# A change to a kernel

A Trainium2 kernel in raw Bass. Each change is traced through the code before it is run; then its result is given, and at the end why.

## The inputs

From the reference program:

~~~python
D_MODEL = 1024
BATCH = 1
SEQ = 1024
DEPTH = 1
MEM_LEN = 256
RW_HEADS = 8
RW_HEAD_DIM = 64
RW_WIDTH = RW_HEADS * RW_HEAD_DIM
DECAY_LORA = 64
AAA_LORA = 64
GATE_LORA = 128
RW_COLS = 3 * RW_WIDTH + DECAY_LORA + AAA_LORA + GATE_LORA
GN_EPS = 64e-5
ML_HEADS = 4
ML_HEAD_DIM = 128
ML_WIDTH = ML_HEADS * ML_HEAD_DIM
ML_CONV = 4
ML_CHUNK = 64
ML_COLS = 4 * ML_WIDTH + 2 * ML_HEADS
ML_NORM_EPS = 1e-6
IN_COLS = RW_COLS + ML_COLS + 2 * D_MODEL
D_FF = 2816
FFN_HALF = 0.5
XA_HEADS = 4
XA_HEAD_DIM = D_MODEL // XA_HEADS
NORM_EPS = 1e-5
kernel_name = "hybrid_rwkv7_mlstm_macaron_memxattn"
~~~

The reference program's inputs, by name, type and shape:

~~~text
x: float32 [1, 1024, 1024]
mem: float32 [1, 256, 1024]
ffn1_norm: float32 [1, 1024]
ffn1_w_gate: float32 [1, 1024, 2816]
ffn1_w_up: float32 [1, 1024, 2816]
ffn1_w_down: float32 [1, 2816, 1024]
mix_norm: float32 [1, 1024]
w_in: float32 [1, 1024, 5896]
rw_mu: float32 [1, 1792]
rw_w0: float32 [1, 512]
rw_w2: float32 [1, 64, 512]
rw_a0: float32 [1, 512]
rw_a2: float32 [1, 64, 512]
rw_g2: float32 [1, 128, 512]
rw_k_k: float32 [1, 512]
rw_k_a: float32 [1, 512]
rw_r_k: float32 [1, 8, 64]
rw_gn_w: float32 [1, 512]
rw_gn_b: float32 [1, 512]
ml_conv_w: float32 [1, 4, 1024]
ml_conv_b: float32 [1, 1024]
ml_i_b: float32 [1, 4]
ml_f_b: float32 [1, 4]
ml_norm: float32 [1, 512]
w_up_rw: float32 [1, 512, 1024]
w_up_ml: float32 [1, 512, 1024]
w_out: float32 [1, 1024, 1024]
xa_norm: float32 [1, 1024]
mem_norm: float32 [1, 1024]
xa_wq: float32 [1, 1024, 1024]
xa_wkv: float32 [1, 1024, 2048]
xa_wo: float32 [1, 1024, 1024]
ffn2_norm: float32 [1, 1024]
ffn2_w_gate: float32 [1, 1024, 2816]
ffn2_w_up: float32 [1, 1024, 2816]
ffn2_w_down: float32 [1, 2816, 1024]
final_norm: float32 [1024]
~~~

## The kernel

This version passes the check below. Parts that the changes do not touch are left out, as marked.

~~~python
from contextlib import ExitStack, nullcontext
import numpy as np
import concourse.bass as bass
from concourse import mybir
P = 128
D = 1024
T = 1024
KD = D // P
HALF = 512
NHALF = T // HALF
MEM = 256
FF = 2816
FFC = FF // P
FF_PARTS = (8, 8, 6)
SEG = 128
NSEG = T // SEG
NH = 8
HD = 64
RC = 4
# ... lines 20 to 23 left out
LEVELS = 7
DEC = SEG + 1
# ... lines 26 to 37 left out
C_ID, C_ONES, C_HONES, C_LOW, C_UP, C_UPEQ, C_LEV = (n * P for n in range(7))
C_ADD = C_LEV + LEVELS * P
# ... lines 40 to 57 left out
        self.next = 0
        assert len(self.where) == self.n
    def sig(self, name):
        assert self.names[self.next % self.n] == name, (name, self.names[self.next % self.n])
        self.next += 1
        return self.sem, 1
    def at(self, name, it):
        return self.sem, (it + 1) * self.n + self.where[name]
# ... lines 66 to 79 stand in the diff
B_DVE = ["dS", "S", "yc", "ve", "g1", "g2", "g3", "y1"]
B_POOL = ["bvb", "ysq", "y2", "y3", "y4"]
M_PE = ["kT", "vT", "S", "num", "dC", "yT"]
M_ACT = ["E", "nm", "ktok", "vtok", "D", "aden", "lnv", "rsv"]
M_DVE = ["P", "qe", "dmax", "rec", "hm", "st", "mv", "ve", "C", "g1", "g2", "g3", "yn", "y1"]
M_POOL = ["arg", "kw", "zg", "dec"]
XP_PE, XP_ACT, XP_DVE = ["S"], ["q", "e"], ["mx", "nmx", "r", "p"]
XO_PE, XO_ACT, XO_DVE = ["T", "O"], ["pt", "hi"], ["lo"]
ROWS_SEQ, ROWS_ACT, FINAL_SEQ = 11, 2, 53
def layer_kernel(nc, a, out):
# ... lines 90 to 106 left out
    def place(group, after, name, shape, dt=F32):
        at = top.get(group, top[after] if after else base)
# ... lines 109 to 132 left out
    def inside(first, byte, name, shape, dt=F32):
        at = top[first] + byte
# ... lines 135 to 151 left out
    dec, cum, Pp, Pi = (place("mix", "small", n, [P, RC, DEC]) for n in ("dec", "cum", "Pp", "Pi"))
    hend, pend = (place("mix", "small", n, [P, RC, 1]) for n in ("hend", "pend"))
# ... lines 154 to 156 left out
    kk, ksq, rkb, ssc, rinv, nw, ga, kmod, alpha, beta, kap, rho, gout, bv, atok, btok, ktok, vtok, W1m = (
        mix(n) for n in ("kk", "ksq", "rkb", "ssc", "rinv", "nw", "ga", "kmod", "alpha", "beta", "kap", "rho", "gout",
                         "bv", "atok", "btok", "ktok", "vtok", "W1m"))
    gu, kka = rkb, nw
    Am, Bm, Mv, Mu, Uf = (mix(n, (P, NH, SEG)) for n in ("Am", "Bm", "Mv", "Mu", "Uf"))
    Ar, Ur, Tr, Wr, Qr = (mix(n, (P, NH, SEG), F32R) for n in ("Ar", "Ur", "Tr", "Wr", "Qr"))
    AL = mix("AL", (P, 2, NH, SEG), F32R)
    Zm, Un = mix("Zm", (P, NH, HD)), mix("Un", (P, NH, HD))
    St, S0s = mix("St", (P, RC, HD)), mix("S0s", (P, RC, HD))
# ... lines 166 to 200 left out
    G = [nc.alloc_psum_tensor(f"G{n}", [P, NHALF, HALF], F32) for n in range(4)]
    def flat(ap):
        return ap.rearrange("p a b -> p (a b)")
    def con(col, n=P, rows=P):
        return cst[0:rows, col:col + n]
    def v1(name, k=0):
        return vec[:, VCOL[name] + k:VCOL[name] + k + 1]
    def vbc(name, width):
        return vec[:, VCOL[name]:VCOL[name] + RC].unsqueeze(2).to_broadcast([P, RC, width])
# ... lines 210 to 254 left out
    f_pe, f_act, f_dve, f_pool = (Steps(sem(n), x) for n, x in (
        ("f_pe", F_PE), ("f_act", F_ACT), ("f_dve", F_DVE), ("f_pool", F_POOL)))
    b_pe, b_act, b_dve, b_pool = (Steps(sem(n), x) for n, x in (
        ("b_pe", B_PE), ("b_act", B_ACT), ("b_dve", B_DVE), ("b_pool", B_POOL)))
    m_pe, m_act, m_dve, m_pool = (Steps(sem(n), x) for n, x in (
        ("m_pe", M_PE), ("m_act", M_ACT), ("m_dve", M_DVE), ("m_pool", M_POOL)))
# ... lines 261 to 264 left out
    ACT_STEPS = (nsq_act, nh_act, mh_act, sp_act, mg_act, l_act, f_act, b_act, m_act, xp_act, xo_act)
    DVE_STEPS = (nsq_dve, nh_dve, mh_dve, rp_dve, cv_dve, sp_dve, mg_dve, f_dve, b_dve, m_dve, xp_dve, xo_dve)
    PE_STEPS = (l_pe, f_pe, b_pe, m_pe, xp_pe, xo_pe)
    POOL_STEPS = (l_pool, f_pool, b_pool, m_pool)
    MIX_FREE, MIX_READY, MIX_DONE = 1, 2, 3
    stream = []
    for f in (1, 2):
# ... lines 272 to 275 left out
        first = 0
        for part, c_ in enumerate(FF_PARTS):
            stream.append(([f"wg{f}", f"wu{f}"], c_, 8, first))
            stream.append(([f"wd{f}_{part}"], KD, c_, 0))
            first += c_
    def runs():
        u = 0
        for names, n, tiles, first in stream:
            yield names, n, tiles, first, u
# ... lines 285 to 318 left out
    def bank_act(n):
        return G[n % 2]
    def bank_dve(n):
        return G[2 + n % 2]
    @block.sync
    def _(sp):
        def segment(ap, i):
# ... lines 326 to 332 stand in the diff
                sp.dma_start(ab[:], rows_d[0:2, :, cols].unsqueeze(0).to_broadcast([P, 2, MH, SEG])).then_inc(rows_in, 16)
                sp.dma_start(tk[:], rows_d[2:4, :, cols].rearrange("k h t -> t k h"),
                             allow_slow_non_contiguous=True).then_inc(rows_in, 16)
            if back:
                sp.wait_ge(*m_dve.at("y1", i - 1))
                sp.dma_start(segment(y_d[RC:KD], i - 1), myo[:]).then_inc(ym_out, 16)
            if front:
                sp.dma_start(zm[:], segment(zml_d, i)).then_inc(zm_in, 16)
        def mixers_io():
            sp.wait_ge(phase_end, 3 * MIX_FREE)
            for k, row in enumerate((arow, erow, grow, mrow)):
                sp.dma_start(rows_d[k], row[:]).then_inc(rows_out, 16)
            sp.wait_ge(rows_out, 4 * 16)
            pipelined(sp, iteration)
            sp.wait_ge(phase_end, 3 * MIX_DONE)
        for names, n, tiles, first, u0 in runs():
            w, m = tiles * P, len(names)
            def load(k, name, idx, u):
                sp.wait_ge(split_made, u + (credit - 1))
                sp.dma_start(raw[:, k, 0:w], a[name][idx]).then_inc(raw_in[k], 16)
# ... lines 353 to 355 left out
            with loop(sp, n // rounds) as i:
                for r in range(rounds):
                    for j, name in enumerate(names):
                        o = r * m + j
                        load((u0 + o) % 2, name, i * rounds + (r + first), i * (rounds * m) + (u0 + o))
    @block.gpsimd
    def _(pool):
# ... lines 363 to 366 left out
        tt = nc.gpsimd.tensor_tensor
        def copies(col, n=NH):
            return con(col).unsqueeze(1).to_broadcast([P, n, P])
# ... lines 370 to 374 left out
        def iteration(i, front, back, more=True):
            F, B, M = f_pool, b_pool, m_pool
            j = i - 1
            def output():
                pool.wait_ge(*b_dve.at("y1", j))
                tt(Ys[:], Ys[:], vbc("rw_gn_w", SEG), ALU.mult).then_inc(*B.sig("y2"))
                pool.wait_ge(*B.at("y2", j))
                tt(Ys[:], Ys[:], bvb[:], ALU.add).then_inc(*B.sig("y3"))
                pool.wait_ge(*B.at("y3", j))
                pool.wait_ge(yr_out, i * 16)
                tt(yo[:], Ys[:], gout[:], ALU.mult).then_inc(*B.sig("y4"))
            if back:
                tt(bvb[:], bv[:], vbc("rw_gn_b", SEG), ALU.add).then_inc(*B.sig("bvb"))
            if front:
                pool.wait_ge(rows_in, i * 32 + 32)
                tt(ab[:, 0], ab[:, 0], copies(C_ADD, MH), ALU.add).then_inc(*M.sig("arg"))
                pool.wait_ge(*f_dve.at("kmod", i))
# ... lines 392 to 394 left out
                pool.wait_ge(*f_act.at("Pi", i))
                tt(kap[:], kmod[:], Pi[:, :, 1:DEC], ALU.mult).then_inc(*F.sig("kap"))
                pool.wait_ge(*b_pe.at("Y", j))
                tt(rho[:], zs[:, 0:4, :], Pp[:, :, 1:DEC], ALU.mult).then_inc(*F.sig("rho"))
            if back:
                pool.wait_ge(*b_dve.at("yc", j))
                tt(ysq[:], Ys[:], Ys[:], ALU.mult).then_inc(*B.sig("ysq"))
# ... lines 402 to 405 left out
            tt(kw[:], mktok[:], Db[:, :, SEG - 1:SEG].to_broadcast([P, MH, SEG]), ALU.mult).then_inc(*M.sig("kw"))
            pool.wait_ge(zm_in, i * 16 + 16)
            tt(zm[:, 12:16, :], zm[:, 12:16, :], vbc("ml_norm", SEG), ALU.mult).then_inc(*M.sig("zg"))
            for n in range(1, MASKED + 1):
                for e, x in enumerate(SETS):
                    if n == 1:
                        pool.wait_ge(*f_dve.at(f"A{x}", i))
                    else:
                        pool.wait_ge(*f_pe.at(f"A0{x}" if n == 2 else f"W{n - 2}{x}", i))
# ... lines 415 to 418 left out
            tt(CN[:], CN[:], Eb[:, :, SEG - 1:SEG].to_broadcast([P, MH, SEG + 1]), ALU.mult).then_inc(*M.sig("dec"))
            if back:
# ... lines 421 to 425 left out
        for names, n, tiles, first, u0 in runs():
            w, total = tiles * P, n * len(names)
            def split(k, u, turn):
                pool.wait_ge(unit_used, u + (credit - 1))
                pool.wait_ge(raw_in[k], turn * 16)
                nc.gpsimd.tensor_tensor(whi[:, k, 0:w], raw[:, k, 0:w], zero[:].to_broadcast([P, w]),
# ... lines 432 to 444 left out
    def _(pe):
# ... lines 446 to 454 left out
        def product(bank, k, tiles, hi, lo, chunk_ready=None):
# ... lines 456 to 473 left out
        def pairs(n, first, body):
            if first:
# ... lines 476 to 481 left out
        def gemm(n, by, tiles=8, hi=hhi, lo=hlo, chunk_ready=None, after_first=None):
            count = c.act if by == "act" else c.dve
            def body(i, first):
                for r in range(min(n, 2)):
# ... lines 486 to 488 left out
                    product(bank, (c.unit + r) % 2, range(tiles), hi, lo,
                            chunk_ready if first and r == 0 else None).then_inc(unit_used, 1)
                    if first and r == 0 and after_first:
# ... lines 492 to 508 left out
        def ffn(nt):
            for part, n in enumerate(FF_PARTS):
                def body(i, first):
                    for r in range(2):
                        act_bank(i * 2 + (c.act + r))
                        unit_ready(i * 4 + (c.unit + 2 * r))
                        product(bank_act(c.act + r), (c.unit + 2 * r) % 2, range(KD), hhi, hlo,
                                norm_chunk if first and r == 0 else None).then_inc(unit_used, 1)
                        if first and r == 0:
# ... lines 518 to 528 left out
        def ahead(i):
            pe.wait_ge(*f_dve.at("Q", i - 1))
            pe.wait_ge(*l_act.at("ad", i))
            for r in range(RC):
                nc.tensor.matmul(G[1][:, 0, r * P:(r + 1) * P], loraw[0:HD, 0, r * P:(r + 1) * P], lora[0:HD, :],
                                 start=True, stop=True)
                last = nc.tensor.matmul(G[1][:, 1, r * P:(r + 1) * P], loraw[HD:P, 0, r * P:(r + 1) * P],
                                        lora[HD:P, :], start=True, stop=True)
            last.then_inc(*l_pe.sig("lora"))
        def iteration(i, front, back, more=True):
            F, B, M = f_pe, b_pe, m_pe
            j = i - 1
            g0, g1, g2, m0, m1 = G[0], G[1], G[2], G[3][:, 0, :], G[3][:, 1, :]
            heads = [(e * RC + r, e, r, slice(e * HD, (e + 1) * HD)) for r in range(RC) for e in range(2)]
# ... lines 543 to 546 left out
            def gram(left, right, dst):
                for n, e, r, rows in heads:
                    last = nc.tensor.matmul(dst[:, e, r * P:(r + 1) * P], left[rows, r, :], right[rows, r, :],
                                            start=True, stop=True)
                return last
# ... lines 552 to 556 left out
            def pair(h):
                return G[3][:, h // 2, h % 2 * (SEG + 1):(h % 2 + 1) * (SEG + 1)]
            def stay_awake(bank, n):
                for _ in range(n):
                    nc.tensor.matmul(bank, idr[:, 0:P], idr[:], start=True, stop=True)
            if front:
                stay_awake(g0[:, 1, :], 6)
                pe.wait_ge(*f_act.at("Zc", i - 1))
                pe.wait_ge(*l_pool.at("sq", i))
                nc.tensor.matmul(g0[:, 0, :], con(C_HONES), flat(ksq[:]), start=True, stop=True).then_inc(*F.sig("ss"))
# ... lines 567 to 595 stand in the diff
                last.then_inc(*B.sig("dS"))
            if front:
                pe.wait_ge(*l_act.at("ta", i))
                pe.wait_ge(*f_pool.at("rkb", i))
                nc.tensor.matmul(g0[:, 1, :], con(C_HONES), flat(rkb[:]), start=True,
# ... lines 601 to 606 stand in the diff
                turn(g0[:, 0, :], alpha).then_inc(*F.sig("aT"))
                pe.wait_ge(*b_dve.at("dS", j))
                pe.wait_ge(*f_dve.at("Q", i - 1))
                turn(g1[:, 1, :], zs[:, 8:12, :]).then_inc(*F.sig("vT"))
                pe.wait_ge(*f_dve.at("bv", i))
                turn(g0[:, 1, :], beta).then_inc(*F.sig("bT"))
                pe.wait_ge(*f_pool.at("kap", i))
                turn(g1[:, 0, :], kap).then_inc(*F.sig("kT"))
            if back:
                pe.wait_ge(*b_act.at("Y1", j))
                nc.tensor.matmul(g2[:, 0, :], con(C_HONES), flat(Ys[:]), start=True, stop=True).then_inc(*B.sig("mean"))
# ... lines 618 to 625 stand in the diff
            if not front:
                return
            pe.wait_ge(*m_act.at("ktok", i))
            for h in range(MH):
                last = nc.tensor.matmul(m0[:, h * SEG:(h + 1) * SEG], zm[:, MH + h, :], zm[:, h, :], start=True, stop=True)
            last.then_inc(*M.sig("S"))
            def four(dst, e, left, right):
                for n in range(e * RC, (e + 1) * RC):
                    last = nc.tensor.matmul(dst[:, e, n % RC * P:(n % RC + 1) * P], left[:, n, :], right(n),
                                            start=True, stop=True)
                return last
            stay_awake(g2[:, 0, :], 3)
            for e, x in enumerate(SETS):
# ... lines 639 to 648 stand in the diff
                    pe.wait_ge(*m_dve.at("qe", i))
                    for h in range(MH):
                        nc.tensor.matmul(pair(h), Pb[:, h, :], mvx[:, h, :], start=True, stop=False)
                        last = nc.tensor.matmul(pair(h), qe[:, h, :], CN[:, h, :], start=False, stop=True)
                    last.then_inc(*M.sig("num"))
                elif n == 3:
                    pe.wait_ge(*m_pool.at("kw", i))
                    pe.wait_ge(*m_dve.at("hm", i))
                    for h in range(MH):
                        last = nc.tensor.matmul(pair(h), kw[:, h, :], mvx[:, h, :], start=True, stop=True)
                    last.then_inc(*M.sig("dC"))
                elif n == 4:
# ... lines 661 to 668 stand in the diff
                    if n <= MASKED:
                        pe.wait_ge(*f_pool.at(f"am{n}{x}", i))
                    elif n == MASKED + 1:
# ... lines 672 to 681 stand in the diff
                mlstm(n)
                pe.wait_ge(*f_act.at(f"Tc{n}b", i))
                four(g0, 1, Tr, lambda n: Wr[:, n, :]).then_inc(*F.sig(f"E{n}b"))
            for x in SETS:
                pe.wait_ge(*f_dve.at(f"U{LEVELS - 1}{x}", i))
            eight(g1, Am, Ur[:].bitcast(F32)).then_inc(*F.sig("F"))
# ... lines 688 to 694 stand in the diff
            if more:
                ahead(i + 1)
            pe.wait_ge(*f_dve.at("Uf", i))
            for n, e, r, rows in heads:
                last = nc.tensor.matmul(g2[rows, 1, r * P:(r + 1) * P], atok[:, r, rows], Uf[:, n, :],
                                        start=True, stop=True)
            last.then_inc(*F.sig("Wst"))
            for n, e, r, rows in heads:
                last = nc.tensor.matmul(g0[:, 0, n * HD:(n + 1) * HD], Bm[:, n, :], vtok[:, r, rows],
                                        start=True, stop=True)
            last.then_inc(*F.sig("Z"))
            for r in range(RC):
                last = nc.tensor.matmul(g2[:, 0, r * P:(r + 1) * P], loraw[:, 1, r * P:(r + 1) * P], gsig[:],
                                        start=True, stop=True)
            last.then_inc(*F.sig("gate"))
        def merge():
            def output_chunk(t):
                pe.wait_ge(*sp_dve.at(f"l{t % 2}", t // 2))
            def body(i, first):
                for r in range(2):
                    for n in range(2):
# ... lines 716 to 722 left out
                        last = product(bank, (c.unit + r) % 2, range(n * RC, (n + 1) * RC),
                                       yhi[:, n * RC:(n + 1) * RC, :], ylo[:, n * RC:(n + 1) * RC, :],
                                       output_chunk if first and r == 0 else None)
# ... lines 726 to 728 left out
        def keys_values():
            for part in range(2):
                with pe.Fori(0, KD // 2) as i:
                    for r in range(2):
# ... lines 733 to 739 left out
                        else:
                            for m in range(2):
                                rows, dst = slice(m * P, (m + 1) * P), bank[:, m, 0:P]
                                for t in range(KD):
                                    wh, wl = whi[:, k, t * P:(t + 1) * P], wlo[:, k, t * P:(t + 1) * P]
                                    nc.tensor.matmul(dst, memhi[:, t, rows], wh, start=t == 0, stop=False)
                                    nc.tensor.matmul(dst, memhi[:, t, rows], wl, start=False, stop=False)
                                    last = nc.tensor.matmul(dst, memlo[:, t, rows], wh, start=False, stop=t == KD - 1)
                        last.then_inc(unit_used, 1)
                c.advance(unit=KD, act=KD)
        def attend(i, front, back):
            g0, g1, g2, g3 = G
            j = i - 1
            if back:
# ... lines 754 to 759 left out
            if front:
                pe.wait_ge(*xp_act.at("e", i - 1))
                pe.wait_ge(*xp_act.at("q", i))
                for h in range(XH):
                    for n in range(2):
                        last = nc.tensor.matmul(flat(g0[:])[:, h * MEM:(h + 1) * MEM], qs[:, 2 * h + n, :],
                                                kTx[:, 2 * h + n, :], start=n == 0, stop=n == 1)
                last.then_inc(*xp_pe.sig("S"))
            if back:
                pe.wait_ge(*xo_act.at("pt", j))
                pe.wait_ge(*xo_dve.at("lo", j - 1))
                for n in range(KD):
                    for m in range(2):
                        last = nc.tensor.matmul(flat(g2[:])[:, n * P:(n + 1) * P], vx[:, m, n * P:(n + 1) * P],
# ... lines 774 to 802 left out
    def _(act):
# ... lines 804 to 814 left out
        def split_chunks(gain, hi, ready, park=False):
            for k in range(KD):
# ... lines 817 to 820 left out
                if gain:
                    activation(hi[:, k, :], x_, ACT.Copy, scale=v1(gain, k)).then_inc(*nh_act.sig(f"c{k % 2}"))
# ... lines 823 to 831 left out
        def norm_root(ms, r):
# ... lines 833 to 837 left out
            activation(r, r, ACT.Exp, scale=-0.5).then_inc(norm_r, 1)
            c.advance(norms=1, dve=1)
        def mem_norm():
# ... lines 841 to 845 left out
            for k in range(KD):
                act.wait_ge(*mh_dve.at(f"h{k % 2}", k // 2))
                activation(memhi[:, k, :], memh[:, k % 2, :], ACT.Copy).then_inc(*mh_act.sig(f"c{k % 2}"))
        def ffn(gain, hi, nms, park=False):
            norm_root(nms, nrx[:])
            for n in FF_PARTS:
                with loop(act, n // 2) as i:
                    for r in range(2):
# ... lines 854 to 856 left out
                        activation(ahi[:, i * 2 + r, :], s1[:], ACT.Copy).then_inc(a_hi, 1)
# ... lines 858 to 909 left out
        def ahead_gate(i):
            activation(gsig[:], zs[:, 13, :], ACT.Tanh, scale=0.5).then_inc(*l_act.sig("gt"))
        def ahead(i, gate=True):
            act.wait_ge(zs_in, i * 16 + 16)
            activation(lora[0:HD, :], zs[0:HD, 12, :], ACT.Tanh).then_inc(*l_act.sig("th"))
            activation(lora[HD:P, :], zs[HD:P, 12, :], ACT.Copy).then_inc(*l_act.sig("ad"))
            act.wait_ge(*l_pe.at("lora", i))
            for r in range(RC):
                last = activation(dec[:, r, 1:DEC], G[1][:, 0, r * P:(r + 1) * P], ACT.Tanh, scale=0.5,
                                  bias=hw0[:, r:r + 1])
            last.then_inc(*l_act.sig("tw"))
            for r in range(RC):
                last = activation(ga[:, r, :], G[1][:, 1, r * P:(r + 1) * P], ACT.Tanh, scale=0.5,
                                  bias=hw0[:, RC + r:RC + r + 1])
            last.then_inc(*l_act.sig("ta"))
            if gate:
                ahead_gate(i)
        def iteration(i, front, back, more=True):
            F, B, M = f_act, b_act, m_act
            j = i - 1
            g0, g1, g2, m0, m1 = G[0], G[1], G[2], G[3][:, 0, :], G[3][:, 1, :]
            if front:
                log_exp_tables()
                act.wait_ge(rows_in, i * 32 + 32)
                act.wait_ge(*m_dve.at("C", i - 1))
                activation(Eb[:], ab[:, 1], ACT.Exp).then_inc(*M.sig("E"))
                activation(nmt[:], tk[:, 1, :], ACT.Exp, scale=-1.0).then_inc(*M.sig("nm"))
                act.wait_ge(*f_dve.at("cc", i))
                activation(flat(Pp[:]), flat(dec[:]), ACT.Exp, scale=-KAPPA).then_inc(*F.sig("P"))
                activation(flat(Pi[:]), flat(dec[:]), ACT.Exp, scale=KAPPA).then_inc(*F.sig("Pi"))
                act.wait_ge(*f_dve.at("ssc", i))
                activation(flat(rinv[:]), flat(ssc[:]), ACT.Ln, scale=2.0 ** 20).then_inc(*F.sig("lnn"))
                act.wait_ge(*F.at("lnn", i))
                activation(flat(rinv[:]), flat(rinv[:]), ACT.Exp, scale=-0.5,
# ... lines 944 to 950 stand in the diff
                for e in range(2):
                    rows = slice(e * HD, (e + 1) * HD)
                    activation(flat(Ys[rows]), g2[rows, e, :], ACT.Copy).then_inc(*B.sig(f"Y{e}"))
            if front:
                for name, dst, src in (("a", atok, g0[:, 0, :]), ("v", vtok, g1[:, 1, :]), ("b", btok, g0[:, 1, :]),
                                       ("k", ktok, g1[:, 0, :])):
                    act.wait_ge(*f_pe.at(f"{name}T", i))
                    if name == "v":
                        act.wait_ge(*b_pe.at("dS", j))
                    activation(flat(dst[:]), src, ACT.Copy).then_inc(*F.sig(f"{name}tok"))
                act.wait_ge(*m_pe.at("kT", i))
                activation(flat(mktok[:]), m0, ACT.Copy).then_inc(*M.sig("ktok"))
                act.wait_ge(*m_pe.at("vT", i))
                activation(mvx[:, :, 0:SEG], m1.rearrange("p (h v) -> p h v", h=MH), ACT.Copy).then_inc(*M.sig("vtok"))
# ... lines 965 to 968 left out
            def output_root():
                act.wait_ge(*b_dve.at("ve", j))
                activation(flat(yrs[:]), flat(yve[:]), ACT.Ln).then_inc(*B.sig("lnv"))
                act.wait_ge(*B.at("lnv", j))
                activation(flat(yrs[:]), flat(yrs[:]), ACT.Exp, scale=-0.5).then_inc(*B.sig("rsv"))
# ... lines 974 to 979 left out
            for e, x in enumerate(SETS):
                act.wait_ge(*f_dve.at(f"A{x}", i))
                activation(half(Ar, e), half(Am, e), ACT.Copy).then_inc(*F.sig(f"Ar{x}"))
            if back:
                output_root()
            for n in range(1, LEVELS):
                for e, x in enumerate(SETS):
                    act.wait_ge(*f_pe.at(f"W{n}{x}", i))
                    activation(half(Wr, e), g1[:, e, :], ACT.Copy).then_inc(*F.sig(f"Wc{n}{x}"))
                    act.wait_ge(*f_pe.at(f"V{n}{x}", i))
                    activation(half(Tr, e), g2[:, e, :], ACT.Copy).then_inc(*F.sig(f"Tc{n}{x}"))
                if n == 1:
                    act.wait_ge(*m_pe.at("num", i))
                    activation(aden[:].rearrange("p (b h) -> p b h", b=2), pairs_of(G[3])[:, :, :, SEG], ACT.Abs).then_inc(
                        *M.sig("aden"))
                if n == 3:
                    act.wait_ge(*m_dve.at("ve", i))
                    activation(mrs[:], mve[:], ACT.Ln).then_inc(*M.sig("lnv"))
                    act.wait_ge(*M.at("lnv", i))
                    activation(mrs[:], mrs[:], ACT.Exp, scale=-0.5).then_inc(*M.sig("rsv"))
            act.wait_ge(*f_pe.at("V", i))
            activation(flat(Tr[:]), flat(g2[:]), ACT.Copy).then_inc(*F.sig("Tc"))
            if more:
                nc.scalar.preload_act_table(ACT.Tanh)
            if more:
                ahead(i + 1, gate=False)
            act.wait_ge(*f_pe.at("Wst", i))
            activation(flat(W1m[:]), g2[:, 1, :], ACT.Copy).then_inc(*F.sig("W1c"))
            act.wait_ge(*f_pe.at("Z", i))
            activation(flat(Zm[:]), g0[:, 0, :], ACT.Copy).then_inc(*F.sig("Zc"))
            act.wait_ge(*f_pe.at("gate", i))
            if back:
                store_output(j)
            activation(flat(gout[:]), g2[:, 0, :], ACT.Copy).then_inc(*F.sig("gev"))
            if more:
                ahead_gate(i + 1)
        def mlstm_rows():
# ... lines 1017 to 1019 left out
            activation(nrow[:], arow[:], ACT.Exp, scale=-1.0).then_inc(act_seq, 1)
# ... lines 1021 to 1023 left out
        def split_load(src, hi):
            with act.Fori(0, KD // 2) as i:
# ... lines 1026 to 1028 left out
                for r in range(2):
                    act.wait_ge(sp_in[r], (i + (c.split + 1)) * 16)
                    activation(hi[:, i * 2 + r, :], ysg[:, r, :], ACT.Copy).then_inc(*sp_act.sig(f"c{r}"))
            c.split += 4
        def merge():
# ... lines 1034 to 1038 left out
            def chunks(i, more):
                for r in range(2):
                    act.wait_ge(*mg_dve.at(f"mo{r}", i))
                    activation(hhi[:, i * 2 + r, :], mo[:, r, :], ACT.Copy).then_inc(*mg_act.sig(f"h{r}"))
# ... lines 1043 to 1048 left out
        def keys_values():
            with act.Fori(0, KD // 2) as i:
                for r in range(2):
                    output_ready(i * 2 + (c.unit + r))
                    activation(kTx[:, i * 2 + r, :], bank_act(c.act + r)[:, 0, 0:MEM], ACT.Copy).then_inc(act_free, 1)
            c.advance(unit=KD, act=KD)
            with act.Fori(0, KD // 2) as i:
                for r in range(2):
                    output_ready(i * 2 + (c.unit + r))
                    activation(vx[:, :, bass.ds((i * 2 + r) * P, P)], bank_act(c.act + r)[:, :, 0:P],
                               ACT.Copy).then_inc(act_free, 1)
            c.advance(unit=KD, act=KD)
        def attend(i, front, back):
            g0, g1, g2, g3 = G
            j = i - 1
            if front:
                act.wait_ge(*xp_pe.at("S", i - 1))
                activation(qs[:], qT[:, :, bass.ds(i * SEG, SEG)], ACT.Copy).then_inc(*xp_act.sig("q"))
            if back:
                act.wait_ge(*xo_pe.at("T", j))
                activation(pxt[:].rearrange("p h m t -> p (h m t)"), flat(g1[:]), ACT.Copy).then_inc(*xo_act.sig("pt"))
            if front:
                act.wait_ge(*xp_dve.at("nmx", i))
                for h in range(XH):
                    last = activation(sx[:, h, :], flat(g0[:])[:, h * MEM:(h + 1) * MEM], ACT.Exp, scale=XA_SCALE,
                                      bias=mx[:, XH + h:XH + h + 1], accum_out=mx[:, 2 * XH + h:2 * XH + h + 1])
                last.then_inc(*xp_act.sig("e"))
            if back:
                act.wait_ge(*xo_pe.at("O", j))
                activation(ahi[:, :, bass.ds(j * SEG, SEG)], flat(g2[:]).rearrange("p (k t) -> p k t", k=KD),
                           ACT.Copy).then_inc(*xo_act.sig("hi"))
# ... lines 1080 to 1126 left out
    def _(dve):
# ... lines 1128 to 1132 left out
        tt, ts, stt = nc.vector.tensor_tensor, nc.vector.tensor_scalar, nc.vector.scalar_tensor_tensor
# ... lines 1134 to 1157 left out
        def residual(scale, gain, hi, lo, t, loaded=None):
            def ready(k):
# ... lines 1160 to 1163 left out
                stt(x_, flat(bank_dve(c.dve + k)[:]), scale, x_, ALU.mult, ALU.add).then_inc(dve_free, 1)
# ... lines 1165 to 1167 left out
        def partial(scale):
            with loop(dve, KD // 2) as i:
                for r in range(2):
                    output_ready(i * 2 + (c.unit + r))
                    x_ = xT[:, i * 2 + r, :]
                    stt(x_, flat(bank_dve(c.dve + r)[:]), scale, x_, ALU.mult, ALU.add).then_inc(dve_free, 1)
# ... lines 1174 to 1264 left out
        def project_gates(first, n):
# ... lines 1266 to 1271 left out
        def newton(S, names, r, v, w, i):
            stt(flat(w[:]), flat(r[:]), -0.5, flat(r[:]), ALU.mult, ALU.mult).then_inc(*S.sig(names[0]))
            dve.wait_ge(*S.at(names[0], i))
            tt(flat(w[:]), flat(w[:]), flat(v[:]), ALU.mult).then_inc(*S.sig(names[1]))
            dve.wait_ge(*S.at(names[1], i))
            stt(flat(r[:]), flat(w[:]), 1.5, flat(r[:]), ALU.add, ALU.mult).then_inc(*S.sig(names[2]))
            dve.wait_ge(*S.at(names[2], i))
        def iteration(i, front, back):
            F, B, M = f_dve, b_dve, m_dve
            j = i - 1
            g0, g1, g2, m0, m1 = G[0], G[1], G[2], G[3][:, 0, :], G[3][:, 1, :]
            def copies(col, n=NH):
                return con(col).unsqueeze(1).to_broadcast([P, n, P])
            def three(ap):
                return ap.rearrange("p (n t) -> p n t", t=SEG)
            def gram(name, dst, src, mask):
                nc.vector.copy_predicated(dst[:], copies(mask).bitcast(U32), three(flat(src[:]))).then_inc(*F.sig(name))
            def output_variance():
                dve.wait_ge(*b_pe.at("var", j))
                ts(flat(yve[:]), g2[:, 1, :], 1.0 / HD, GN_EPS, ALU.mult, ALU.add).then_inc(*B.sig("ve"))
            def output_norm():
                dve.wait_ge(*b_act.at("rsv", j))
                newton(B, ("g1", "g2", "g3"), yrs, yve, ynw, j)
                tt(Ys[:], Ys[:], yrs[:], ALU.mult).then_inc(*B.sig("y1"))
            if front:
# ... lines 1297 to 1304 left out
                tt(dec[:], cum[:], hend[:].to_broadcast([P, RC, DEC]), ALU.subtract).then_inc(*F.sig("cc"))
# ... lines 1306 to 1314 left out
                dve.wait_ge(*f_pe.at("ss", i))
                ts(flat(ssc[:]), g0[:, 0, :], 1e-24, None, ALU.max).then_inc(*F.sig("ssc"))
            if front:
# ... lines 1318 to 1322 left out
                dve.wait_ge(*f_act.at("Pi", i))
                tt(alpha[:], kk[:], Pp[:, :, 0:SEG], ALU.mult).then_inc(*F.sig("alpha"))
                dve.wait_ge(*F.at("kka", i))
                tt(beta[:], kka[:], Pi[:, :, 1:DEC], ALU.mult).then_inc(*F.sig("beta"))
            if back:
                dve.wait_ge(*b_pe.at("dS", j))
                tt(St[:], S0s[:], g1[:, 1, 0:RC * HD].rearrange("p (r v) -> p r v", r=RC), ALU.add).then_inc(*B.sig("dS"))
                dve.wait_ge(*B.at("dS", j))
                tt(St[:], St[:], pend[:].to_broadcast([P, RC, HD]), ALU.mult).then_inc(*B.sig("S"))
            if front:
                dve.wait_ge(*f_pe.at("bonus", i))
                dve.wait_ge(*b_pool.at("bvb", j))
                tt(bv[:], three(g0[:, 1, :]), zs[:, 8:12, :], ALU.mult).then_inc(*F.sig("bv"))
            if back:
                dve.wait_ge(*b_pe.at("mean", j))
                stt(flat(Ys[:]), g2[:, 0, :], -1.0 / HD, flat(Ys[:]), ALU.mult, ALU.add).then_inc(*B.sig("yc"))
            if not front:
                output_variance()
                output_norm()
                return
            dve.wait_ge(*f_pe.at("A", i))
            tt(pend[:], Pp[:, :, DEC - 1:DEC], con(C_ONES, 1).unsqueeze(1).to_broadcast([P, RC, 1]),
               ALU.mult).then_inc(*F.sig("pend"))
            def four(e):
                return slice(e * RC, (e + 1) * RC)
            def first(e):
                dve.wait_ge(*f_pe.at(f"A0{SETS[e]}", i))
                tt(Ur[:, four(e), :], copies(C_ID, RC), three(g1[:, e, :]), ALU.subtract).then_inc(*F.sig(f"U0{SETS[e]}"))
            def update(n, e):
                done = F.sig(f"U{n}{SETS[e]}")
                dve.wait_ge(*f_pe.at(f"E{n}{SETS[e]}", i))
                if n <= MASKED:
                    tt(Ur[:, four(e), :], Ur[:, four(e), :].bitcast(F32), three(g0[:, e, :]), ALU.subtract).then_inc(*done)
                    return
                b = 1 << n
                for top in range(0, P, 2 * b):
                    block = ts(Ur[top:top + b, four(e), top + b:top + 2 * b], three(g0[top:top + b, e, :])[:, :, top + b:top + 2 * b],
                               -1.0, None, ALU.mult)
                block.then_inc(*done)
            for e, x in enumerate(SETS):
                tt(AL[:, 0, four(e), :], three(g1[:, e, :]), copies(C_LEV, RC), ALU.mult).then_inc(*F.sig(f"am0{x}"))
                nc.vector.copy_predicated(Am[:, four(e), :], copies(C_LOW, RC).bitcast(U32),
# ... lines 1365 to 1389 stand in the diff
                    dve.wait_ge(*M.at("dmax", i))
                    nc.vector.reciprocal(aden[:], aden[:]).then_inc(*M.sig("rec"))
                    dve.wait_ge(*M.at("rec", i))
                    tt(hm[:].rearrange("p (b h) v -> p b h v", b=2), pairs_of(G[3])[:, :, :, 0:SEG],
                       aden[:].rearrange("p (b h) -> p b h", b=2).unsqueeze(3).to_broadcast([P, 2, 2, SEG]),
                       ALU.mult).then_inc(*M.sig("hm"))
                    dve.wait_ge(*M.at("hm", i))
# ... lines 1397 to 1405 left out
                    ts(mve[:], mmv[:, :, 1], ML_EPS, None, ALU.add).then_inc(*M.sig("ve"))
                if n == 3:
# ... lines 1408 to 1410 left out
                    tt(CN4, CN4, pairs_of(G[3]), ALU.add).then_inc(*M.sig("C"))
                    dve.wait_ge(*m_act.at("rsv", i))
                    stt(mnw[:], mrs[:], -0.5, mrs[:], ALU.mult, ALU.mult).then_inc(*M.sig("g1"))
                    dve.wait_ge(*M.at("g1", i))
                    tt(mnw[:], mnw[:], mve[:], ALU.mult).then_inc(*M.sig("g2"))
                    dve.wait_ge(*M.at("g2", i))
                    stt(mrs[:], mnw[:], 1.5, mrs[:], ALU.add, ALU.mult).then_inc(*M.sig("g3"))
                    dve.wait_ge(*M.at("g3", i))
# ... lines 1419 to 1431 stand in the diff
            assert c.seq == ROWS_SEQ, c.seq
            dve.wait_ge(x_in, 2 * 16)
            step(ts(grow[:], grow[:], gbias[:, 1:2], None, ALU.add))
            step(ts(ifr[:], ifr[:], gbias[:, 0:1], None, ALU.add))
            step(ts(brow[:], grow[:], 0.0, None, ALU.min))
            dve.wait_ge(act_seq, ROWS_ACT + 3)
            step(tt(brow[:], brow[:], nrow[:], ALU.subtract))
# ... lines 1439 to 1447 left out
            step(tt(erow[:, SEG:T].rearrange("p (n t) -> p n t", n=NSEG - 1),
                    arow[:, SEG:T].rearrange("p (n t) -> p n t", n=NSEG - 1),
                    before.to_broadcast([MH, NSEG - 1, SEG]), ALU.add))
# ... lines 1451 to 1457 left out
        def merge():
            S = mg_dve
            with dve.Fori(0, KD // 2) as i:
                for r in range(2):
                    output_ready(i * 2 + (c.unit + r))
                    dve.wait_ge(sg_in[r], i * 32 + 32)
                    dve.wait_ge(*S.at(f"l{r}", i - 1))
                    banks = [bank_act(c.act + n) if r else bank_dve(c.dve + n) for n in range(2)]
                    tt(mo[:, r, :], sg[:, r, 0, :], flat(banks[0][:]), ALU.mult).then_inc(*S.sig(f"p{r}"))
                    tt(sg[:, r, 1, :], sg[:, r, 1, :], flat(banks[1][:]), ALU.mult).then_inc(*S.sig(f"q{r}"))
                    dve.wait_ge(*S.at(f"q{r}", i))
                    dve.sem_inc(act_free if r else dve_free, 2)
                    tt(mo[:, r, :], mo[:, r, :], sg[:, r, 1, :], ALU.add).then_inc(*S.sig(f"mo{r}"))
                    dve.wait_ge(*mg_act.at(f"h{r}", i))
                    tt(hlo[:, i * 2 + r, :], mo[:, r, :], hhi[:, i * 2 + r, :].bitcast(F32),
                       ALU.subtract).then_inc(*S.sig(f"l{r}"))
            c.advance(unit=KD, act=KD, dve=KD)
        def attend(i, front, back):
            S, (g0, g1, g2, g3) = xp_dve, G
            j = i - 1
            if front:
                dve.wait_ge(*xp_pe.at("S", i))
                nc.vector.reduce_max(mx[:, 0:XH], flat(g0[:]).rearrange("p (h m) -> p h m", h=XH),
                                     AX_X).then_inc(*S.sig("mx"))
                dve.wait_ge(*S.at("mx", i))
                ts(mx[:, XH:2 * XH], mx[:, 0:XH], -XA_SCALE, None, ALU.mult).then_inc(*S.sig("nmx"))
                dve.wait_ge(*xp_act.at("e", i))
                nc.vector.reciprocal(mx[:, 3 * XH:4 * XH], mx[:, 2 * XH:3 * XH]).then_inc(*S.sig("r"))
                dve.wait_ge(*S.at("r", i))
                dve.wait_ge(*xo_pe.at("T", j))
                tt(px[:], sx[:], mx[:, 3 * XH:4 * XH].unsqueeze(2).to_broadcast([P, XH, MEM]),
                   ALU.mult).then_inc(*S.sig("p"))
            if back:
                dve.wait_ge(*xo_act.at("hi", j))
                cols = bass.ds(j * SEG, SEG)
                tt(alo[:, :, cols], flat(g2[:]).rearrange("p (k t) -> p k t", k=KD), ahi[:, :, cols].bitcast(F32),
# ... lines 1494 to 1512 left out
        step(nc.vector.tensor_copy(idr[:].rearrange("p (n t) -> p n t", n=RC),
                                   con(C_ID).unsqueeze(1).to_broadcast([P, RC, P])))
        step(nc.vector.tensor_copy(Am[:], con(C_ID).unsqueeze(1).to_broadcast([P, NH, P])))
        for m in (Bm, Mv, Mu, St, dec, CN):
# ... lines 1517 to 1527 left out
        def queries(first, n):
            for k in range(first, first + n):
# ... lines 1530 to 1548 left out
def constants():
# ... lines 1550 to 1553 left out
    c[:, C_HONES:C_HONES + P] = p // HD == f // HD
    c[:, C_LOW:C_LOW + P] = f < p
    c[:, C_UP:C_UP + P] = p < f
    c[:, C_UPEQ:C_UPEQ + P] = p <= f
    for n in range(LEVELS):
# ... lines 1559 to 1580 left out
        at = 0
# ... lines 1582 to 1616 left out
~~~

## The check

Each version is built for the chip and then run in the instruction-level simulator with its race detector on. The run must end, and the outputs must be finite and agree with the reference within bounds. A version can fail by a data race, a semaphore race, a deadlock, NaN or inf, wrong values, a read of memory that it has not written, or a refusal by the build. The simulator fills memory that was never written with NaN and refuses most reads of bytes that still belong to an earlier tile.

## Change 1, to the kernel above

~~~diff
--- before.py
+++ after.py
@@ -66,14 +66,16 @@
 L_PE, L_ACT, L_POOL = ["lora"], ["th", "ad", "tw", "ta", "gt"], ["kkr", "sq"]
 SETS = ("a", "b")
 MASKED = 4
-F_PE = (["ss", "bonus", "aT", "vT", "bT", "kT", "A", "Mu"] + [f"A0{x}" for x in SETS] + ["Mv", "B"]
-        + [f"{y}{n}{x}" for n in range(1, LEVELS) for ys in (("W", "V"), ("E",)) for x in SETS for y in ys]
-        + ["F", "V", "UQ", "Wst", "Z", "gate"])
+LATE = {5: ["Mu"], 6: ["Mv"]}
+F_PE = (["ss", "bonus", "aT", "vT", "bT", "kT", "A"] + [f"A0{x}" for x in SETS]
+        + [y for n in range(1, LEVELS) for y in [f"W{n}a", f"V{n}a", f"W{n}b", f"V{n}b", f"E{n}a"] + LATE.get(n, [])
+           + [f"E{n}b"]]
+        + ["F", "V", "B", "UQ", "Wst", "Z", "gate"])
 F_ACT = (["P", "Pi", "lnn", "rinv", "atok", "vtok", "btok", "ktok"] + [f"Ar{x}" for x in SETS]
          + [f"{y}{n}{x}" for n in range(1, LEVELS) for x in SETS for y in ("Wc", "Tc")] + ["Tc", "W1c", "Zc", "gev"])
 F_DVE = (["dec", "scan", "hend", "cc", "gs", "av", "gu", "kmod", "ssc", "n1", "n2", "rin", "kk", "kka",
-          "alpha", "beta", "bv", "pend"] + [y for x in SETS for y in (f"am0{x}", f"A{x}")] + ["Mu", "U0a", "Mv", "U0b", "S0s", "B"]
-         + [f"U{n}{x}" for n in range(1, LEVELS) for x in SETS] + ["Q", "Uf"])
+          "alpha", "beta", "bv", "pend"] + [y for x in SETS for y in (f"am0{x}", f"A{x}")] + ["U0a", "U0b"]
+         + [y for n in range(1, LEVELS) for y in [f"U{n}a", f"U{n}b"] + LATE.get(n, [])] + ["Q", "S0s", "B", "Uf"])
 F_POOL = ["rk", "rkb", "kap", "rho"] + [f"am{n}{x}" for n in range(1, MASKED + 1) for x in SETS]
 B_PE = ["U", "Y", "dS", "mean", "var"]
 B_ACT = ["Un", "Y0", "Y1", "lnv", "rsv"]
@@ -326,7 +328,8 @@
             return ap.rearrange("u p t -> p u t")[:, :, bass.ds(i * SEG, SEG)]
         def iteration(i, front, back):
             if front:
-                sp.wait_ge(*f_dve.at("Mu", i - 1))
+                sp.wait_ge(*f_dve.at("Ab", i - 1))
+                sp.wait_ge(*f_pool.at("rho", i - 1))
                 sp.dma_start(zs[:], segment(zrw_d, i)).then_inc(zs_in, 16)
                 sp.wait_ge(*m_act.at("D", i - 1))
                 cols = bass.ds(i * SEG, SEG)
@@ -567,29 +570,28 @@
             if back:
                 pe.wait_ge(*f_act.at("gev", j))
                 for n, e, r, rows in heads:
-                    nc.tensor.matmul(g2[:, e, r * HD:(r + 1) * HD], Uf[:, n, :], Zm[:, n, :], start=r == 0, stop=False,
+                    nc.tensor.matmul(G[3][:, e, r * HD:(r + 1) * HD], Uf[:, n, :], Zm[:, n, :], start=r == 0, stop=False,
                                      skip_group_check=True)
                 for n, e, r, rows in heads:
-                    last = nc.tensor.matmul(g2[:, e, r * HD:(r + 1) * HD], W1m[rows, r, :], S0s[rows, r, :],
+                    last = nc.tensor.matmul(G[3][:, e, r * HD:(r + 1) * HD], W1m[rows, r, :], S0s[rows, r, :],
                                             start=False, stop=r == RC - 1, skip_group_check=True)
                 last.then_inc(*B.sig("U"))
-            if back:
-                pe.wait_ge(*b_act.at("Un", j))
                 for n, e, r, rows in heads:
-                    nc.tensor.matmul(g2[rows, e, r * P:(r + 1) * P], vtok[:, r, rows], Mv[:, n, :], start=r == 0,
+                    nc.tensor.matmul(g2[rows, e, r * P:(r + 1) * P], S0s[rows, r, :], rho[rows, r, :], start=r == 0,
                                      stop=False, skip_group_check=True)
                 for n, e, r, rows in heads:
-                    nc.tensor.matmul(g2[rows, e, r * P:(r + 1) * P], Un[:, n, :], Mu[:, n, :], start=False,
+                    nc.tensor.matmul(g2[rows, e, r * P:(r + 1) * P], vtok[:, r, rows], Mv[:, n, :], start=False,
                                      stop=False, skip_group_check=True)
-                for n, e, r, rows in heads:
-                    last = nc.tensor.matmul(g2[rows, e, r * P:(r + 1) * P], S0s[rows, r, :], rho[rows, r, :],
-                                            start=False, stop=r == RC - 1, skip_group_check=True)
-                last.then_inc(*B.sig("Y"))
                 if front:
                     pe.wait_ge(*l_act.at("ta", i))
                 for n, e, r, rows in heads:
                     nc.tensor.matmul(g1[rows, 1, r * HD:(r + 1) * HD], ktok[:, r, rows], vtok[:, r, rows],
                                      start=r == 0, stop=False, skip_group_check=True)
+                pe.wait_ge(*b_act.at("Un", j))
+                for n, e, r, rows in heads:
+                    last = nc.tensor.matmul(g2[rows, e, r * P:(r + 1) * P], Un[:, n, :], Mu[:, n, :], start=False,
+                                            stop=r == RC - 1, skip_group_check=True)
+                last.then_inc(*B.sig("Y"))
                 for n, e, r, rows in heads:
                     last = nc.tensor.matmul(g1[rows, 1, r * HD:(r + 1) * HD], btok[:, r, rows], Un[:, n, :],
                                             start=False, stop=r == RC - 1, skip_group_check=True)
@@ -601,6 +603,7 @@
                                  stop=True).then_inc(*F.sig("bonus"))
                 pe.wait_ge(zm_in, i * 16 + 16)
                 pe.wait_ge(*m_dve.at("y1", i - 1))
+                pe.wait_ge(*b_act.at("Un", j))
                 turn(m0, zm[:, MH:2 * MH, :]).then_inc(*M.sig("kT"))
                 turn(m1, zm[:, 2 * MH:3 * MH, :]).then_inc(*M.sig("vT"))
                 pe.wait_ge(*f_dve.at("alpha", i))
@@ -618,8 +621,6 @@
             if front:
                 pe.wait_ge(*f_act.at("ktok", i))
                 gram(alpha, beta, g1).then_inc(*F.sig("A"))
-                pe.wait_ge(*f_pool.at("rho", i))
-                gram(beta, rho, g0).then_inc(*F.sig("Mu"))
             if back:
                 pe.wait_ge(*b_pool.at("ysq", j))
                 nc.tensor.matmul(g2[:, 1, :], con(C_HONES), flat(ysq[:]), start=True, stop=True).then_inc(*B.sig("var"))
@@ -639,10 +640,6 @@
                 pe.wait_ge(*f_dve.at(f"am0{x}", i))
                 pe.wait_ge(*f_dve.at(f"A{x}", i))
                 four(g1, e, AL[:, 0], lambda n: idr[:, 0:P]).then_inc(*F.sig(f"A0{x}"))
-            pe.wait_ge(*b_dve.at("ve", j))
-            gram(kap, rho, g2).then_inc(*F.sig("Mv"))
-            pe.wait_ge(*f_dve.at("Mu", i))
-            gram(kap, alpha, g0).then_inc(*F.sig("B"))
             def mlstm(n):
                 if n == 1:
                     pe.wait_ge(*m_act.at("vtok", i))
@@ -661,8 +658,16 @@
                     pe.wait_ge(*m_dve.at("C", i))
                     pe.wait_ge(*m_dve.at("yn", i))
                     turn(m0, hm).then_inc(*M.sig("yT"))
+                    stay_awake(g0[:, 1, :], 2)
+                elif n == 5:
+                    pe.wait_ge(*m_dve.at("y1", i))
+                    pe.wait_ge(*f_pool.at("rho", i))
+                    gram(beta, rho, G[3]).then_inc(*F.sig("Mu"))
+                elif n == 6:
+                    pe.wait_ge(*f_dve.at("Mu", i))
+                    gram(kap, rho, G[3]).then_inc(*F.sig("Mv"))
                 else:
-                    stay_awake(g0[:, 1, :], 3)
+                    stay_awake(g0[:, 1, :], 4)
             for n in range(1, LEVELS):
                 for e, x in enumerate(SETS):
                     pe.wait_ge(*f_dve.at(f"U{n - 1}{x}", i))
@@ -672,10 +677,8 @@
                         pe.wait_ge(*f_act.at(f"Ar{x}", i))
                     four(g1, e, AL[:, n % 2] if n <= MASKED else Ar, lambda n: Ur[:, n, :]).then_inc(*F.sig(f"W{n}{x}"))
                     if n == 1:
-                        pe.wait_ge(*f_dve.at("Mv", i))
+                        pe.wait_ge(*b_dve.at("ve", j))
                     four(g2, e, Ur, lambda n: idr[:, 0:P]).then_inc(*F.sig(f"V{n}{x}"))
-                if n == 1:
-                    pe.wait_ge(*f_dve.at("B", i))
                 stay_awake(g0[:, 1, :], 2)
                 pe.wait_ge(*f_act.at(f"Tc{n}a", i))
                 four(g0, 0, Tr, lambda n: Wr[:, n, :]).then_inc(*F.sig(f"E{n}a"))
@@ -688,7 +691,9 @@
             for n in range(NH):
                 last = nc.tensor.matmul(flat(g2[:])[:, n * P:(n + 1) * P], Ur[:, n, :], idr[:, 0:P], start=True, stop=True)
             last.then_inc(*F.sig("V"))
-            stay_awake(g0[:, 0, :], 8)
+            pe.wait_ge(*f_dve.at("Mv", i))
+            gram(kap, alpha, G[3]).then_inc(*F.sig("B"))
+            stay_awake(g0[:, 0, :], 4)
             pe.wait_ge(*f_act.at("Tc", i))
             pe.wait_ge(*f_dve.at("Q", i))
             eight(g0, Tr, Qr).then_inc(*F.sig("UQ"))
@@ -944,7 +949,7 @@
                            bias=cst[:, C_RSC:C_RSC + 1]).then_inc(*F.sig("rinv"))
             if back:
                 act.wait_ge(*b_pe.at("U", j))
-                activation(Un[:].rearrange("p (e r) v -> p e (r v)", e=2), g2[:, :, 0:RC * HD], ACT.Copy,
+                activation(Un[:].rearrange("p (e r) v -> p e (r v)", e=2), G[3][:, :, 0:RC * HD], ACT.Copy,
                            scale=-1.0).then_inc(*B.sig("Un"))
                 act.wait_ge(*b_pe.at("Y", j))
                 act.wait_ge(*b_pool.at("y4", j - 1))
@@ -1365,25 +1370,16 @@
                                           three(g1[:, e, :])).then_inc(*F.sig(f"A{x}"))
             if back:
                 output_variance()
+            first(0)
+            first(1)
             dve.wait_ge(*m_act.at("D", i))
             dve.wait_ge(*m_pe.at("S", i))
             stt(flat(Pb[:]), m0, ML_SCALE, flat(Db[:]), ALU.mult, ALU.mult).then_inc(*M.sig("P"))
-            gram("Mu", Mu, g0, C_UPEQ)
-            first(0)
-            dve.wait_ge(*f_pe.at("Mv", i))
             stt(flat(qe[:]), zm[:, 0:MH, :].rearrange("p h t -> p (h t)"), ML_SCALE, flat(Eb[:]), ALU.mult,
                 ALU.mult).then_inc(*M.sig("qe"))
-            gram("Mv", Mv, g2, C_UPEQ)
-            first(1)
-            dve.wait_ge(*b_dve.at("S", j))
-            dve.wait_ge(*f_pe.at("B", i))
-            tt(S0s[:], St[:], Pi[:, :, 0:1].to_broadcast([P, RC, HD]), ALU.mult).then_inc(*F.sig("S0s"))
-            gram("B", Bm, g0, C_UP)
             for n in range(1, LEVELS):
                 update(n, 0)
                 update(n, 1)
-                if n == 1 and back:
-                    output_norm()
                 if n == 2:
                     dve.wait_ge(*m_act.at("aden", i))
                     tt(aden[:], aden[:], nmt[:], ALU.max).then_inc(*M.sig("dmax"))
@@ -1419,13 +1415,23 @@
                     for h in range(MH):
                         last = ts(hm[:, h, :], hm[:, h, :], mmv[:, h, 0:1], mrs[:, h:h + 1], ALU.subtract, ALU.mult)
                     last.then_inc(*M.sig("yn"))
-                if n == 5:
+                if n == 4:
                     dve.wait_ge(*m_pe.at("yT", i))
                     dve.wait_ge(*m_pool.at("zg", i))
                     dve.wait_ge(ym_out, i * 16 + 16)
                     tt(myo[:], three(m0), zm[:, 12:16, :], ALU.mult).then_inc(*M.sig("y1"))
+                    if back:
+                        output_norm()
+                if n == 5:
+                    gram("Mu", Mu, G[3], C_UPEQ)
+                if n == 6:
+                    gram("Mv", Mv, G[3], C_UPEQ)
             dve.wait_ge(*f_pe.at("F", i))
             tt(Qr[:], copies(C_ID), three(flat(g1[:])), ALU.subtract).then_inc(*F.sig("Q"))
+            dve.wait_ge(*b_dve.at("S", j))
+            dve.wait_ge(*f_pe.at("B", i))
+            tt(S0s[:], St[:], Pi[:, :, 0:1].to_broadcast([P, RC, HD]), ALU.mult).then_inc(*F.sig("S0s"))
+            gram("B", Bm, G[3], C_UP)
             dve.wait_ge(*f_pe.at("UQ", i))
             tt(flat(Uf[:]), flat(Ur[:]).bitcast(F32), flat(g0[:]), ALU.add).then_inc(*F.sig("Uf"))
         def mlstm_rows():
~~~

### Trace

1. Hunks in order.
- Name lists: F_PE drops "Mu", "Mv", "B" from the front and places Mu in level 5, Mv in level 6, B after "V". F_DVE moves Mu and Mv after U5b and U6b, and S0s and B after Q.
- Sync: the reload of `zs` waits on f_dve "Ab" and f_pool "rho" of i-1 in place of "Mu".
- PE back part: U goes to G[3] instead of g2; Y starts with S0s·rho, then vtok·Mv, and Un·Mu comes last; the wait on Un moves below the ktok·vtok half of dS.
- PE front: a wait on b_act "Un" j before the turns into m0 and m1; the three early grams are gone, and Mu, Mv, B now land in G[3].
- PE level 1: a wait on b_dve "ve" before V1; the waits on Mv and B go.
- ACT: Un reads G[3].
- DVE: `first(0)`, `first(1)` earlier; y1 and output_norm at n == 4; Mu and Mv masks at 5 and 6; S0s and B after Q.

2. `sig` asserts the name order. PE level 5 issues W5a V5a W5b V5b E5a, `mlstm(5)` = Mu, E5b; the list gives the same. Level 6 has Mv in the same place. Then F, V, B, UQ, Wst, Z, gate agree. DVE issues am0a Aa am0b Ab U0a U0b, levels with Mu after U5b and Mv after U6b, then Q S0s B Uf. M_DVE ends "g3", "yn", "y1": yn is at n == 3 and y1 at n == 4. B_DVE keeps ve, g1..g3, y1. B_PE keeps U, Y, dS. No assertion trips.

3. Does the zs reload now come too early? zs readers: kkr, rk and rho on Pool, vT on PE, kmod and bv on DVE, the lora and gate activations on ACT. Ab on DVE follows `dve.wait_ge(*f_pe.at("A", i))`, and A is behind vT on PE, where matmuls complete in program order. bv precedes it on DVE. Pool reads end with rho, now waited for explicitly. ACT's reads of zs sit before its "Pi", which DVE waited for at alpha. The new pair covers every printed reader.

4. U in G[3]. The last user of G[3] in iteration j is DVE's `gram("B", Bm, G[3], C_UP)`, which precedes Uf on DVE. PE waited `f_dve.at("Uf", i)` in iteration j before Wst, so U of the next trip is ordered after that read. Head e writes bank e, columns r*64, with start at r == 0. The K=64 products of row tiles 0 and 64 go to different banks, so two row tiles do not share a bank and quadrant.

5. After U, ACT reads `G[3][:, :, 0:RC * HD]` behind b_pe "U". The turns kT and vT overwrite both banks, and `pe.wait_ge(*b_act.at("Un", j))` stands before them. In trip 0 j is -1 and `at` gives `where`, a value the other j-1 waits of this loop also depend on; the front-only trip is no different there. In the drain trip the turns are skipped.

6. Y reordered. g2 was last read by ACT's gout copy, and `f_act.at("gev", j)` is waited before U. Rows e in bank e start with S0s·rho; the vtok and Un products accumulate, and r == RC-1 of Un·Mu stops. With start only at r == 0, columns of r = 1..3 find their bits cleared and overwrite, as the Trainium skill's PSUM page states for a matmul without first_mm. The sum has the same three terms. Operands: rho of j was waited for by PE at n == 5 of j, and Pool rewrites it only after b_pe "Y" j. Mv, Mu and S0s precede Uf on DVE, which PE has passed.

7. dS's first half now runs before Un. It writes g1 bank 1; its readers are the ga activations, closed by `l_act.at("ta", i)`, and Q, closed by PE's earlier f_dve "Q" or "Uf" wait. In the drain trip no lookahead exists and Uf of j suffices. btok·Un stays behind the Un wait.

8. Mu in G[3] at level 5. Earlier occupants: num, dC, yT. PE waits m_dve "y1" i; DVE's y1 reads m0 last, and aden, hm and C reads precede it. So both banks are free. Can the wait hang? DVE reaches y1 after U4b; PE issued yT at mlstm(4) before E4b, with C and yn from DVE's n == 3. zg is an early Pool step, and ym_out depends on Sync storing y1 of i-1. Then output_norm needs ACT's rsv j, issued before ACT's level loop. No cycle appears.

9. Who guards DVE's `gram("Mu", Mu, G[3], C_UPEQ)`, which has no wait of its own? update(5,1) waited E5b, issued after Mu on PE, and later matmuls finish later. Mv is likewise behind E6b. Mv's write waits f_dve "Mu" and B's write waits f_dve "Mv". PE blocked for Mv has already issued E6b and F, so DVE can proceed. After B, DVE's S0s waits f_pe "B"; PE's UQ needs only Q and Tc, both signalled independently. That chain runs through.

10. Longer lives. alpha and beta are rewritten by DVE itself in i+1, after its B of i waited for PE's B. kap is rewritten by Pool behind f_dve "kmod" i+1, also behind B. Pi is rewritten by ACT behind f_dve "cc" i+1, after S0s. St feeds S0s behind b_dve "S" j. Bm is read at Z, after Uf. All six survive.

11. Removed waits. g0: bT's reader btok precedes f_act "ktok", so stay_awake and E1 can write g0; level n's bank 1 filler follows W{n}b, which waited U{n-1}b. The n = 2 and n = 4 fillers sit in the same window. The four fillers on g0 bank 0 follow U6a. g2: V1b needs var's reader done, closed by ve j; the g2 bank 0 filler before it touches mean's bank, whose reader yc came before ysq and var.

12. qe used to follow f_pe "Mv". It reads zm and Eb: m_pe "S" lies behind zm_in, and m_act "D" lies behind E. Its old reader, num of i-1, is older on PE. The moved y1 frees zm for reload at n == 4; qe, S, kT, vT and zg are finished then.

13. output_norm later delays Pool's y2..y4. Pool's last masked product am4 and dec are issued before the `if back` block near lines 420-425, whose body is left out; ACT's store of j comes after the levels. The declarations of yrs and ynw are left out too, so extended lives of yrs and ynw cannot be checked there.

14. Weighing: every moved producer has a wait or queue order that closes it. The riskiest new access is U and the three grams sharing G[3] with the mLSTM products; `pe.wait_ge(*b_act.at("Un", j))` and `pe.wait_ge(*m_dve.at("y1", i))` close it. The remaining doubt is in the unseen overlays. The forecast is that the version passes.

Verdict before the run: it passes the check (chance of passing: 82 in 100).

### Result

The version passed the check. It also gave the right result on a Trainium2 chip.

## Why change 1 passed

A near version failed with a data race:

~~~text
PsumBankConflict: PSUM bank conflict (core 0): PE WRITE(G3) and the earlier PE WRITE(G3) both use PSUM bank 7, partitions 0-31, and nothing orders them: the earlier instruction is PE instruction #5765 and engine PE is only synchronized with PE instructions through #5749. PSUM collision: two Tensor Engine matmuls from different row tiles (stationary operands at SBUF partitions 0 and 64, tiling mode 64x128) write the same PSUM bank quadrant (partitions 0-127 and 0-127) without ordering. The PE array runs different row tiles of one tiling mode concurrently; on trn2 this is NRT error 1004 (PSUM_COLLISION) at 4 or more fp32 columns per matmul and silently wrong sums at 1-2 columns.
[cut]
~~~

From that version to this one:

~~~diff
--- before.py
+++ after.py
@@ -571,8 +571,8 @@
                 pe.wait_ge(*f_act.at("gev", j))
                 for n, e, r, rows in heads:
-                    nc.tensor.matmul(m1[:, n * HD:(n + 1) * HD], Uf[:, n, :], Zm[:, n, :], start=r + e == 0, stop=False,
+                    nc.tensor.matmul(G[3][:, e, r * HD:(r + 1) * HD], Uf[:, n, :], Zm[:, n, :], start=r == 0, stop=False,
                                      skip_group_check=True)
                 for n, e, r, rows in heads:
-                    last = nc.tensor.matmul(m1[:, n * HD:(n + 1) * HD], W1m[rows, r, :], S0s[rows, r, :],
+                    last = nc.tensor.matmul(G[3][:, e, r * HD:(r + 1) * HD], W1m[rows, r, :], S0s[rows, r, :],
                                             start=False, stop=r == RC - 1, skip_group_check=True)
                 last.then_inc(*B.sig("U"))
@@ -604,6 +604,6 @@
                 pe.wait_ge(zm_in, i * 16 + 16)
                 pe.wait_ge(*m_dve.at("y1", i - 1))
+                pe.wait_ge(*b_act.at("Un", j))
                 turn(m0, zm[:, MH:2 * MH, :]).then_inc(*M.sig("kT"))
-                pe.wait_ge(*b_act.at("Un", j))
                 turn(m1, zm[:, 2 * MH:3 * MH, :]).then_inc(*M.sig("vT"))
                 pe.wait_ge(*f_dve.at("alpha", i))
@@ -950,5 +950,6 @@
             if back:
                 act.wait_ge(*b_pe.at("U", j))
-                activation(flat(Un[:]), m1, ACT.Copy, scale=-1.0).then_inc(*B.sig("Un"))
+                activation(Un[:].rearrange("p (e r) v -> p e (r v)", e=2), G[3][:, :, 0:RC * HD], ACT.Copy,
+                           scale=-1.0).then_inc(*B.sig("Un"))
                 act.wait_ge(*b_pe.at("Y", j))
                 act.wait_ge(*b_pool.at("y4", j - 1))
~~~

U could most easily have broken. `W1m[rows, r, :]` and `S0s[rows, r, :]` start at SBUF partition 0 for e = 0 and 64 for e = 1, and `heads` alternates e. These K=64 products therefore come from two row tiles in turn, and each writes all 128 output partitions.

The passing destination, `G[3][:, e, r * HD:(r + 1) * HD]`, gives each row tile its own PSUM bank. The near version sent every head to `m1[:, n * HD:(n + 1) * HD]`, which is one bank. Its message reports PE writes to G3 in bank 7 from stationary operands at partitions 0 and 64 that nothing orders. The pair is likely two W1m products, since the message gives no source line.

The deciding rule is stated by the message and by the Trainium skill's PSUM page: different row tiles of one tiling mode must not write one bank and quadrant unordered. Disjoint columns do not help.

Using both banks moves two other things. Un reads `G[3][:, :, 0:RC * HD]`, and `pe.wait_ge(*b_act.at("Un", j))` now precedes both turns, since kT overwrites m0 as well. The three new grams also pick bank e, and they are ordered by m_dve "y1", f_dve "Mu" and f_dve "Mv".

The trace in hindsight. Step 4 decided it: it named row tiles 0 and 64 and saw that they "go to different banks", exactly where the near version failed. Steps 5, 8 and 9 closed the reuse of G[3].



Step 5 rested on left-out lines for the start value behind `at` in trip 0, and step 13 on unseen overlays and Pool lines. The pass settles both for the simulator's checks, and the chip run gave the right result.

To carry over. When products whose stationary operands start at partitions 0 and 64 are moved to another PSUM place, check that the two row tiles, in one tiling mode, do not share a bank and quadrant unordered, then check that every bank now used is read before its next writer.
